# A change to a kernel

A Trainium2 kernel in raw Bass. Each change is traced through the code before it is run; then its result is given, and at the end why.

## The inputs

From the reference program:

~~~python
D_MODEL = 1024
BATCH = 1
SEQ = 512
DEPTH = 1
MIX_WIDTH = D_MODEL
HEAD_DIM = 64
ATT_WIDTH = MIX_WIDTH // 2
ATT_HEADS = ATT_WIDTH // HEAD_DIM
IDX_HEADS = 4
IDX_DIM = HEAD_DIM
TOPK_MAX = 256
Q_BLOCK = 128
ROPE_THETA = 10000.0
INDEXER_SCALE = (IDX_HEADS ** -0.5) * (IDX_DIM ** -0.5)
SSD_WIDTH = MIX_WIDTH - ATT_WIDTH
SSD_HEAD_DIM = 64
SSD_HEADS = SSD_WIDTH // SSD_HEAD_DIM
SSD_GROUPS = 2
D_STATE = 64
CONV_WIDTH = 4
CONV_CH = SSD_WIDTH + 2 * SSD_GROUPS * D_STATE
CHUNK = 128
N_GROUPS_MOE = 4
EXPERTS_PER_GROUP = 4
N_EXPERTS = N_GROUPS_MOE * EXPERTS_PER_GROUP
TOP_K_IN_GROUP = 2
EXPERT_FF = 256
ALPHA = (2 * DEPTH) ** 0.25
BETA = (8 * DEPTH) ** -0.25
LN_EPS = 1e-5
IN_SPLIT_SIZES = (ATT_WIDTH, HEAD_DIM, HEAD_DIM, IDX_HEADS * IDX_DIM, IDX_DIM, IDX_HEADS, SSD_WIDTH, CONV_CH, SSD_HEADS)
IN_WIDTH = sum(IN_SPLIT_SIZES)
IN_SPLIT_POINTS = tuple(int(v) for v in np.cumsum(IN_SPLIT_SIZES)[:-1])
DEPTH_2 = 2
MEM_LEN = 256
RNN_WIDTH = D_MODEL
def setup_inputs(seed=0):
    out = dict(first_inputs(seed))
    for name, value in second_inputs(seed + 1).items():
        if name != "x":
            out[name + "_2"] = value
    return out
def setup_inputs(seed=0):
    import zlib
    import numpy as np
    out = dict(_drawn_inputs(seed))
    spreads = {}
    factors = {'conv_b': 5.777,
     'b_route_group': 18.599,
     'b_route_expert': 8.0,
     'conv_b_2': 6.6,
     'b_rg_2': 200.0,
     'b_ig_2': 64.0,
     'sinks_2': 24.508}
    for name, (base, spread) in spreads.items():
        noise = np.random.default_rng([zlib.crc32(name.encode()), seed]).standard_normal(out[name].shape)
        drawn = base * np.exp(spread * noise) if base else spread * noise
        out[name] = jnp.asarray(drawn.astype(out[name].dtype))
    for name, factor in factors.items():
        out[name] = (out[name] * factor).astype(out[name].dtype)
    return out
~~~

## The kernel

This version passes the check below. Parts that the changes do not touch are left out, as marked.

~~~python
from contextlib import ExitStack
import numpy as np
import concourse.bass as bass
from concourse import mybir
ALU = mybir.AluOpType
ACT = mybir.ActivationFunctionType
F32 = mybir.dt.float32
F32R = mybir.dt.float32r
AX = mybir.AxisListType
P = 128
T = 512
NT = T // P
D = 1024
KD = D // P
HD = 64
# ... lines 16 to 24 left out
LAYERS, MEM = 2, 256
ALPHA2 = 4 ** 0.25
Q_HEADS2, KV_HEADS2, X_HEADS = 16, 2, 4
FF2 = 2816
XR0, GR0, QQ0, KK0, VV0, GRNN0, GATT0 = 0, 1024, 2048, 3072, 3200, 3328, 4352
SLAB, RING = 1024, 3
# ... lines 31 to 33 left out
FF_HALVES = ((0, 12), (12, 10))
L_BASE = N_FIRST + N_EXPERT * EXPERTS
SLABS = L_BASE + LAYERS * N_LAYER
CONSTS = [("ident", 128), ("rot1", 128), ("dup", 128), ("duprot", 128), ("rot2", 128), ("swap", 128),
# ... lines 38 to 50 stand in the diff
              "taps0", "convolved", "activated", "sp_in", "sp_exp", "sp_sum", "sp_log", "sp_done",
# ... lines 52 to 58 stand in the diff
    eye = np.eye(P, dtype=np.float32)
    c["ident"] = eye
    rot1, rot2, dup, swap = (np.zeros((P, P), np.float32) for _ in range(4))
# ... lines 62 to 88 left out
    turned = (np.arange(P) % HD < 16)[:, None]
# ... lines 90 to 92 left out
def build(nc, A, out):
    KB = 1024
    top = [(nc.sbuf_base + 63) // 64 * 64]
    def place(name, shape, dtype=F32, offset=None):
        size = 4 * int(np.prod(shape[1:]))
        if offset is None:
            offset, top[0] = top[0], (top[0] + size + 63) // 64 * 64
        else:
            offset = arena + offset * KB
        return nc.alloc_sbuf_tensor_at(name, shape, dtype, offset=offset)
    w_raw = place("w_raw", [P, RING, SLAB])
    w_hi = place("w_hi", [P, RING, SLAB], F32R)
    w_lo = place("w_lo", [P, RING, SLAB], F32R)
    res = place("res", [P, NT, D])
    x_hi = place("x_hi", [P, KD, T], F32R)
    x_lo = place("x_lo", [P, KD, T], F32R)
# ... lines 109 to 114 left out
    lam = place("lam", [P, 8, KD])
# ... lines 116 to 124 left out
    vbuf = place("vbuf", [P, 2, T])
# ... lines 126 to 140 left out
    consts = {}
    at = 0
    for name, width in CONSTS:
        consts[name] = const[:, at:at + width]
        at += width
    ident = consts["ident"]
    ps = nc.alloc_psum_tensor("ps", [P, 8, 512], F32)
# ... lines 148 to 173 left out
    qf = place("qf", [P, 8, T], F32, 0)
    kr = place("kr", [P, T], F32, 16)
    ks = place("ks", [P, 2, T], F32, 18)
    vr = place("vr", [P, T], F32, 22)
    vt2 = place("vt2", [P, NT, P], F32, 24)
    sc2 = place("sc2", [P, 2, 2, 256], F32, 26)
    pt2 = place("pt2", [P, 2, 2, 256], F32, 30)
    ot2 = place("ot2", [P, NT, D], F32, 34)
    oh2 = place("oh2", [P, KD, T], F32R, 50)
# ... lines 183 to 188 stand in the diff
    ga = place("ga", [P, KD, T], F32, 66)
    t8 = place("t8", [P, KD, T], F32, 34)
    t4 = place("t4", [P, 4, T], F32, 82)
# ... lines 192 to 194 left out
    mem_h = place("mem_h", [P, KD, MEM], F32R, 8)
    mem_l = place("mem_l", [P, KD, MEM], F32R, 16)
    kc = place("kc", [P, KD, MEM], F32, 24)
    vc = place("vc", [P, 2, D], F32, 32)
    qc = place("qc", [P, KD, T], F32, 40)
# ... lines 200 to 204 left out
    fh = place("fh", [P, 12, T], F32R, 0)
    fl = place("fl", [P, 12, T], F32R, 24)
    fsg = place("fsg", [P, 2, 2, T], F32, 48)
    fhd = place("fhd", [P, 2, T], F32, 56)
# ... lines 209 to 221 left out
    with ExitStack() as ctx:
# ... lines 223 to 229 left out
        hi_done, lo_done, slab_used = sem("hi_done"), sem("lo_done"), sem("slab_used")
# ... lines 231 to 243 left out
        def view(w):
            return w.rearrange("(k p) n -> p k n", p=P)
        def f_pair(v, c0, width=256):
            for h in range(2):
                yield v[:, 4 * h:4 * h + 4, c0:c0 + width]
        def rows(v, ks_, c0=0):
# ... lines 250 to 265 left out
        def expert_down(e):
            v = view(A["w_down"][0][e])
            for h in range(2):
# ... lines 269 to 275 stand in the diff
                yield from f_pair(view(A["w_br_attn_2"][l]), 256 * p)
# ... lines 277 to 284 left out
            for p in range(4):
                yield from f_pair(w, GRNN0 + 256 * p)
# ... lines 287 to 296 stand in the diff
                for p in range(n // 2):
                    yield from f_pair(wi, 128 * c0 + 256 * p)
# ... lines 299 to 301 left out
        def _(sync):
            slab = Count()
            def load(src):
                slot = slab.n % RING
# ... lines 306 to 335 left out
            def low(slot, value):
                pool.wait_ge(hi_done, value)
                pool.tensor_tensor(w_lo[:, slot, :], w_raw[:, slot, :], w_hi[:, slot, :].bitcast(F32),
                                   ALU.subtract).then_inc(lo_done, 1)
# ... lines 340 to 345 left out
        def _(pe):
            slab, phase = Count(), Count()
            used_later = [False]
            def mm(o, a, b, first=True, last=True, inc=None):
                ins = pe.matmul(o, a, b, start=first, stop=last)
                if inc is not None:
                    assert not used_later[0]
                    ins.then_inc(s[inc], 1)
                elif used_later[0]:
                    ins.then_inc(slab_used, 1)
                    used_later[0] = False
                return ins
            def flip(o, a, inc=None):
                n = a.shape[0]
                ins = pe.transpose(o, a, ident[:n, :n])
                if inc is not None:
                    assert not used_later[0]
                    ins.then_inc(s[inc], 1)
                elif used_later[0]:
                    ins.then_inc(slab_used, 1)
                    used_later[0] = False
            def flush():
                if used_later[0]:
                    pe.drain().then_inc(slab_used, 1)
                    used_later[0] = False
            def barrier():
                flush()
                pe.drain().then_inc(arrived, 1)
                pe.wait_ge(go[phase.n % 2], 1)
                pe.drain()
                phase.n += 1
            def take():
                pe.wait_ge(lo_done, slab.at(1))
                slab.n += 1
                return (slab.n - 1) % RING
            def three(o, ah, al, bh, bl, first, last, inc=None):
                mm(o, ah, bh, first, False)
                mm(o, al, bh, False, False)
                return mm(o, ah, bl, False, last, inc)
            def three_t(o, xh, xl, wh, wl, first, last, inc=None):
# ... lines 386 to 415 stand in the diff
                    for k in range(KD):
                        tk, wk = slice(t * P, t * P + P), slice(k * width, k * width + width)
                        three_t(ps[:, bank, t * step:t * step + width], x_hi[:, k, tk], x_lo[:, k, tk],
                                w_hi[:, slot, wk], w_lo[:, slot, wk], k == 0, k == KD - 1,
                                inc if (t == NT - 1 and k == KD - 1) else None)
                used_later[0] = True
            def to_features(src, tiles=NT):
                for k in range(KD):
# ... lines 424 to 432 stand in the diff
                        flip(ps[:, k, t * P:t * P + P], res[:, t, k * P:k * P + P],
                             "transposed" if t == NT - 1 else None)
# ... lines 435 to 531 left out
            for c in range(NT):
# ... lines 533 to 549 left out
                for g in range(S_GROUPS):
                    pe.wait_ge(s["decayed"], 2 * c + g + 1)
                    for h in range(4):
                        q = (g * 4 + h) * HD
                        mm(ps[:, 4, q:q + HD], lm[:, g, h, :], xdt[:, c, q:q + HD],
                           inc="chunk_products" if (h == 3 and g == 1) else None)
            barrier()
            to_features(ot1)
# ... lines 558 to 564 stand in the diff
                    pe.wait_ge(s["silu_done"], 2 * e + 2)
                pair_f((0, 1), x_hi, x_lo, inc="gates_full")
                if e is not None:
                    pe.wait_ge(s["hidden"], 2 * e + 2)
                pair_f((2, 3), x_hi, x_lo, inc="ups_full")
            def down(e):
                flush()
                pe.wait_ge(s["hidden_lo"], 2 * e + 2)
                for half in range(2):
                    slot = take()
                    for t in range(NT):
                        pe.wait_ge(s["downs_free"], 8 * e + (4 * half + t + 1))
                        tk = slice(t * P, t * P + P)
# ... lines 578 to 584 left out
            pe.sem_inc(s["downs_free"], 4)
# ... lines 586 to 589 left out
            slab.leave()
# ... lines 591 to 616 stand in the diff
                    lo, w = max(i - 1, 0) * P, width2(unit)
# ... lines 618 to 621 left out
                def values2(unit, h, j):
                    kv = HD * (unit[1] // 4)
# ... lines 624 to 641 stand in the diff
                barrier()
                for g in range(2):
                    for h in range(2):
                        slot = take()
                        for q in range(4):
# ... lines 647 to 650 left out
                            for kk in range(2):
                                k, col = 4 * h + 2 * blk + kk, (2 * blk + kk) * 256 + c * P
# ... lines 653 to 676 stand in the diff
                    for h in range(2):
# ... lines 678 to 686 left out
                to_features(ot3)
# ... lines 688 to 707 stand in the diff
        def _(act):
            slab, phase = Count(), Count()
            links = [0]
            def link(ins):
                links[0] += 1
                ins.then_inc(s["act_link"], 1)
                act.wait_ge(s["act_link"], links[0])
            def barrier():
                act.drain().then_inc(arrived, 1)
                act.wait_ge(go[phase.n % 2], 1)
# ... lines 718 to 728 stand in the diff
                    act.activation(w_hi[:, n % RING, :], w_raw[:, n % RING, :], ACT.Copy).then_inc(hi_done, 1)
                    slab.n += 1
            def load(*pairs):
                for dst, src in pairs:
                    act.dma_start(dst, src).then_inc(s["params_landed"], 16)
            def high_parts(hi, nt=T, affine=None):
# ... lines 735 to 773 left out
            def softplus(e, x, log, u):
                act.wait_ge(s["sp_in"], 1)
                act.activation(e, x, ACT.Exp, scale=-1.0).then_inc(s["sp_exp"], 1)
                act.wait_ge(s["sp_sum"], 1)
                act.activation(log, u, ACT.Ln).then_inc(s["sp_log"], 1)
            def per_feature(name, l):
                return A[name + "_f"][l]
            def load_norm(g, b, l):
                load((gain[:, 0, :], A[g][l].partition_broadcast(P)), (gain[:, 1, :], A[b][l].partition_broadcast(P)),
                     (gain_f[:, 0, :], per_feature(g, l)), (gain_f[:, 1, :], per_feature(b, l)))
# ... lines 784 to 787 left out
            def norm_high_parts():
                high_parts(x_hi, affine=lambda k: (gain_f[:, 0, k:k + 1], gain_f[:, 1, k:k + 1]))
# ... lines 790 to 866 left out
            high_parts(oh1, affine=lambda k: (1.0, 0.0) if k < 4 else (norm_w[:, k - 4:k - 3], 0.0))
# ... lines 868 to 879 stand in the diff
            act.wait_ge(s["gate_in"], 1)
# ... lines 881 to 899 left out
            barrier()
# ... lines 901 to 937 stand in the diff
                        act.wait_ge(s["products"], 4 * p + c + 1)
                        if p >= 1:
                            act.wait_ge(s["banks_read"], 2 * (p - 1) + c + 1)
                        act.activation(sgm[:, c, :], ps[:, b + c, :], ACT.Sigmoid).then_inc(s["evacuated"], 1)
# ... lines 942 to 968 left out
                for j in range(8):
# ... lines 970 to 972 left out
                    act.activation(vbuf[:, j % 2, :], ps[:, j, :], ACT.Sigmoid, bias=gate_bias[:, 1, j:j + 1])\
                       .then_inc(s["i_done"], 1)
                    if j % 4 == 3:
                        split(1)
# ... lines 977 to 999 stand in the diff
                    for j in (2 * p, 2 * p + 1):
                        act.wait_ge(s["chunk_ready"], j + 1)
                        act.activation(mh[:, j, :], mg[:, j, :], ACT.Copy).then_inc(s["hi_ready"], 1)
                    split(2)
# ... lines 1004 to 1016 stand in the diff
# ... lines 1017 to 1019 left out
                for t in range(2):
# ... lines 1021 to 1060 stand in the diff
        def _(dve):
            phase = Count()
            links = [0]
            def link(ins):
                links[0] += 1
                ins.then_inc(s["dve_link"], 1)
                dve.wait_ge(s["dve_link"], links[0])
            def barrier():
                dve.wait_ge(arrived, 2)
                dve.drain()
                dve.sem_clear(phase_range)
                dve.sem_clear(arrived)
                dve.sem_clear(go[1 - phase.n % 2])
                dve.drain().then_inc(go[phase.n % 2], 1)
                phase.n += 1
                links[0] = 0
            def low_parts(hi, lo, source, nt=T, count=KD):
                for k in range(count):
                    dve.wait_ge(s["hi_ready"], k + 1)
                    dve.tensor_tensor(lo[:, k, 0:nt], source(k), hi[:, k, 0:nt].bitcast(F32), ALU.subtract)\
                       .then_inc(s["lo_ready"], 1)
            def from_banks(nt=T):
                return lambda k: ps[:, k, 0:nt]
# ... lines 1084 to 1164 left out
            def residual_gain(scale=None):
                for t in range(NT):
                    ins = dve.tensor_tensor(res[:, t, :], res[:, t, :], gain[:, 0, :], ALU.mult)
                link(ins)
                for t in range(NT):
                    ins = dve.tensor_tensor(res[:, t, :], res[:, t, :], gain[:, 1, :], ALU.add)
                link(ins)
                if scale is not None:
                    link(dve.tensor_scalar(res[:, :, :], res[:, :, :], scale, None, ALU.mult))
# ... lines 1174 to 1179 left out
                dve.tensor_tensor(rl[:, 0, :], ps[:, j, :], sin, ALU.mult).then_inc(s["banks_read"], 1)
# ... lines 1181 to 1293 left out
            low_parts(oh1, ol1, from_vbuf)
# ... lines 1295 to 1301 stand in the diff
                                   route_b[:, :].unsqueeze(1).broadcast_to([P, NT, 20]), ALU.add))
# ... lines 1303 to 1342 left out
                    dve.tensor_tensor(ehd[:, c, :], esg[:, c, :], ps[:, 2 + c, :], ALU.mult).then_inc(s["hidden"], 1)
# ... lines 1344 to 1347 left out
            def expert_sum(e):
                for half in range(2):
                    for t in range(NT):
# ... lines 1351 to 1353 left out
                        dve.scalar_tensor_tensor(y, ps[:, 4 + t, :], gate, y, ALU.mult, ALU.add)\
                           .then_inc(s["downs_free"], 1)
# ... lines 1356 to 1358 left out
                expert_hidden(e + 1)
# ... lines 1360 to 1387 stand in the diff
                attention(UNITS2, width2, sc2, mask2, HD ** -0.5,
                          lambda unit: heads(ot2[:, unit[0], P * unit[1]:P * unit[1] + P], 2),
# ... lines 1390 to 1396 stand in the diff
                        dve.wait_ge(s["evacuated"], 2 * p + c + 1)
                        dve.wait_ge(s["products"], 4 * p + 2 + c + 1)
                        dve.tensor_tensor(mg[:, 2 * p + c, :], sgm[:, c, :], ps[:, b + 2 + c, :], ALU.mult)\
                           .then_inc(s["banks_read"], 1)
                barrier()
                for j in range(8):
                    dve.wait_ge(s["taps0"], j + 1)
                    for back in (1, 2, 3):
                        ins = dve.scalar_tensor_tensor(xc2[:, j, back:T], t4[:, j % 4, 0:T - back],
# ... lines 1406 to 1408 left out
                    ins.then_inc(s["convolved"], 1)
                low_parts(yh, yl, lambda k: xc2[:, k, :])
                barrier()
                for j in range(8):
                    dve.wait_ge(s["i_done"], j + 1)
                    dve.tensor_tensor(xc2[:, j, :], xc2[:, j, :], vbuf[:, j % 2, :], ALU.mult).then_inc(s["i_used"], 1)
# ... lines 1415 to 1439 stand in the diff
                    for c in range(2):
                        j = 2 * p + c
                        dve.wait_ge(s["evacuated"], j + 1)
# ... lines 1443 to 1445 left out
                        dve.wait_ge(s["banks_read"], j + 1)
                        dve.tensor_tensor(mg[:, j, :], mg[:, j, :], vbuf[:, c, :], ALU.add).then_inc(s["chunk_ready"], 1)
                    for j in (2 * p, 2 * p + 1):
                        dve.wait_ge(s["hi_ready"], j + 1)
                        dve.tensor_tensor(ml[:, j, :], mg[:, j, :], mh[:, j, :].bitcast(F32), ALU.subtract)
# ... lines 1451 to 1461 stand in the diff
                barrier()
                low_parts(oh3, ol3, from_banks())
# ... lines 1464 to 1505 stand in the diff
          "w_ig_2", "w_br_rnn_2", "w_br_attn_2", "sinks_2", "w_out_2", "ln1_g_2", "ln1_b_2",
# ... lines 1507 to 1529 left out
~~~

## The check

Each version is built for the chip and then run in the instruction-level simulator with its race detector on. The run must end, and the outputs must be finite and agree with the reference within bounds. A version can fail by a data race, a semaphore race, a deadlock, NaN or inf, wrong values, a read of memory that it has not written, or a refusal by the build. The simulator fills memory that was never written with NaN and refuses most reads of bytes that still belong to an earlier tile.

## Change 1, to the kernel above

~~~diff
--- before.py
+++ after.py
@@ -38,13 +38,13 @@
           ("tri", 128), ("cmask", 128), ("cmask_t", 128), ("swamask", 256), ("one", 128),
           ("cos1", T), ("sin1", T), ("cos2", T), ("sin2", T)]
 NCONST = sum(n for _, n in CONSTS)
-LAYER_BARRIERS = 20
+LAYER_BARRIERS = 12
 PHASE_SEMS = ("params_landed", "act_link", "dve_link",
               "products",
               "evacuated",
               "banks_read",
               "transposed", "hi_ready", "lo_ready", "chunk_ready",
-              "turned",
+              "small_products", "turned",
               "scores", "scores_read", "maxima", "probs", "sink_exp", "probs_t", "probs_t_copied", "values", "values_read",
               "summed", "variance", "deviation", "normalised",
               "relu", "relu_used", "dt_products",
@@ -52,7 +52,7 @@
               "cumulated", "decay_in", "decays", "tokens_x",
               "cb_products", "decay_masked", "decay_exp", "decayed", "chunk_products", "state_ready",
               "square_sum", "gate_in", "gate_exp",
-              "gates_full", "ups_full", "silu_done", "hidden", "hidden_hi", "hidden_lo", "downs_full", "downs_free",
+              "first_half_summed", "gates_full", "ups_full", "silu_done", "hidden", "hidden_hi", "hidden_lo", "downs_full", "downs_free",
               "r_done", "i_done", "i_used", "tanh_done", "decay_done", "mult2", "mult", "gelu_done")
 def tables():
     c = {}
@@ -183,6 +183,7 @@
     ol2 = place("ol2", [P, KD, T], F32R, 66)
     sgm = place("sgm", [P, 2, T], F32, 82)
     mg = place("mg", [P, KD, T], F32, 0)
+    gg = place("gg", [P, KD, T], F32, 50)
     xc2 = place("xc2", [P, KD, T], F32, 16)
     yh = place("yh", [P, KD, T], F32R, 34)
     yl = place("yl", [P, KD, T], F32R, 50)
@@ -269,7 +270,7 @@
                 yield v[:, :, 512 * h:512 * h + 512]
         def layer_slabs(l):
             w = view(A["w_in_2"][l])
-            for c0 in [*range(QQ0, KK0, 256), KK0]:
+            for c0 in [KK0, *range(QQ0, KK0, 256)]:
                 yield from f_pair(w, c0)
             for p in range(4):
                 yield from f_pair(w, GATT0 + 256 * p)
@@ -287,10 +288,10 @@
                 yield from f_pair(view(A["w_br_rnn_2"][l]), 256 * p)
             yield from rows(view(A["w_out_2"][l]), range(KD))
             for p in range(4):
+                yield from f_pair(view(A["cq_w_2"][l]), 256 * p)
+            for p in range(4):
                 yield from f_pair(view(A["ckv_w_2"][l]), 256 * p)
             yield from rows(view(A["ckv_w_2"][l]), range(KD), D)
-            for p in range(4):
-                yield from f_pair(view(A["cq_w_2"][l]), 256 * p)
             yield from rows(view(A["co_w_2"][l]), range(KD))
             wi, wo = view(A["ffn_wi_2"][l]), view(A["ffn_wo_2"][l])
             for c0, n in FF_HALVES:
@@ -386,30 +387,42 @@
                 mm(o, xh, wh, first, False)
                 mm(o, xh, wl, False, False)
                 return mm(o, xl, wh, False, last, inc)
-            def pair_f(banks, xh, xl, width=256, nt=T, inc="products"):
+            def pair_f(banks, xh, xl, width=256, nt=T, inc="products", follow=False):
                 for h in range(2):
                     slot = take()
                     for c, m in enumerate((P, width - P)):
                         for kk in range(4):
                             k, col, end = 4 * h + kk, kk * width + c * P, kk == 3
+                            if follow and c == 0:
+                                pe.wait_ge(s["lo_ready"], k + 1)
                             ins = three(ps[:m, banks[c], 0:nt], w_hi[:, slot, col:col + m], w_lo[:, slot, col:col + m],
                                         xh[:, k, 0:nt], xl[:, k, 0:nt], k == 0, k == 7,
                                         inc if (h == 1 and end) else None)
                             if h == 0 and end and c == 1:
                                 ins.then_inc(slab_used, 1)
                 used_later[0] = True
-            def rows_t(xh, xl, n, tiles=NT):
-                for k in range(n):
+            def rows_t(xh, xl, n, tiles=NT, norm=True):
+                def part(t, half, k, slot):
+                    tk, wk = slice(t * P, t * P + P), slice(512 * half, 512 * half + 512)
+                    return three_t(ps[:, 2 * t + half, :], xh[:, k, tk], xl[:, k, tk], w_hi[:, slot, wk],
+                                   w_lo[:, slot, wk], k == 0, k == n - 1,
+                                   "products" if (k == n - 1 and half == 1) else None)
+                single = n - RING if norm else n
+                for k in range(single):
                     slot = take()
                     for t in range(tiles):
                         for half in range(2):
-                            tk, wk = slice(t * P, t * P + P), slice(512 * half, 512 * half + 512)
-                            ins = three_t(ps[:, 2 * t + half, :], xh[:, k, tk], xl[:, k, tk],
-                                          w_hi[:, slot, wk], w_lo[:, slot, wk], k == 0, k == n - 1,
-                                          "products" if (k == n - 1 and half == 1) else None)
+                            ins = part(t, half, k, slot)
                     if k < n - 1:
                         ins.then_inc(slab_used, 1)
-                used_later[0] = True
+                used_later[0] = not norm
+                if norm:
+                    slots = [take() for _ in range(RING)]
+                    for t in range(tiles):
+                        for half in range(2):
+                            for i, slot in enumerate(slots):
+                                part(t, half, single + i, slot)
+                    pe.drain().then_inc(slab_used, RING)
             def narrow_t(bank, width, step, inc):
                 slot = take()
                 for t in range(NT):
@@ -424,9 +437,9 @@
                     for t in range(tiles):
                         flip(ps[:, k, t * P:t * P + P], src[:, t, k * P:k * P + P],
                              "transposed" if t == tiles - 1 else None)
-            def normed_to_features():
-                flush()
-                pe.wait_ge(s["summed"], NT)
+            def normed_to_features(banks_in_use=True):
+                if banks_in_use:
+                    pe.wait_ge(s["summed"], NT)
                 for t in range(NT):
                     pe.wait_ge(s["normalised"], t + 1)
                     for k in range(KD):
@@ -558,7 +571,7 @@
             barrier()
             rows_t(oh1, ol1, KD)
             normed_to_features()
-            barrier()
+            pe.wait_ge(s["lo_ready"], KD)
             narrow_t(7, 20, 32, "products")
             def up(e):
                 if e is not None:
@@ -591,26 +604,42 @@
             slab.n += (EXPERTS - 2) * N_EXPERT
             down(EXPERTS - 1)
             barrier()
+            normed_to_features(banks_in_use=False)
             barrier()
             with pe.Fori(0, LAYERS) as l:
                 slab.enter(l * N_LAYER)
                 n0, b0 = slab.n, phase.n
-                to_features(res)
-                barrier()
+                smalls = [0]
+                def small_bank():
+                    n = smalls[0]
+                    smalls[0] += 1
+                    if n >= 2:
+                        pe.wait_ge(s["banks_read"], n - 1)
+                    return ps[:, 6 + n % 2, :]
+                def turn(source, evacuated):
+                    bank = small_bank()
+                    pe.wait_ge(s["evacuated"], evacuated)
+                    mm(bank, consts["rot2"], source, inc="small_products")
+                pair_f((0, 1), x_hi, x_lo)
+                pair_f((2, 3), x_hi, x_lo)
+                flush()
+                turn(kr[:, :], 1)
+                pe.wait_ge(s["evacuated"], 2)
+                bank = small_bank()
+                for t in range(NT):
+                    flip(bank[:, t * P:t * P + P], vr[:, t * P:t * P + P], "small_products" if t == NT - 1 else None)
+                pair_f((4, 5), x_hi, x_lo)
+                flush()
+                bank = small_bank()
+                pe.wait_ge(s["turned"], 1)
+                mm(bank, consts["swap"], ks[:, 0, :], inc="small_products")
                 for p in range(4):
-                    pair_f((2 * p, 2 * p + 1), x_hi, x_lo)
-                pe.wait_ge(s["evacuated"], 2)
-                pair_f((0, 1), x_hi, x_lo)
-                barrier()
-                for c in range(8):
-                    mm(ps[:, c, :], consts["rot2"], qf[:, c, :], inc="products")
-                pe.wait_ge(s["banks_read"], 1)
-                mm(ps[:, 0, :], consts["rot2"], kr[:, :], inc="products")
-                pe.wait_ge(s["banks_read"], 2)
-                for t in range(NT):
-                    flip(ps[:, 1, t * P:t * P + P], vr[:, t * P:t * P + P], "products" if t == NT - 1 else None)
-                pe.wait_ge(s["turned"], 9)
-                mm(ps[:, 2, :], consts["swap"], ks[:, 0, :], inc="products")
+                    if p < 2:
+                        pe.wait_ge(s["evacuated"], 2 * p + 2)
+                        pair_f((2 * p, 2 * p + 1), x_hi, x_lo)
+                        flush()
+                    for c in (2 * p, 2 * p + 1):
+                        turn(qf[:, c, :], 3 + c)
                 barrier()
                 def scores2(u, unit):
                     i, p = unit
@@ -624,18 +653,21 @@
                     return vt2[:, max(unit[0] - 1, 0) + j, kv:kv + HD]
                 attention(UNITS2, width2, sc2, pt2, scores2, values2)
                 barrier()
-                to_features(ot2)
-                barrier()
-                def gated(xh, xl):
+                def gated(xh, xl, follow=False):
                     for p in range(4):
                         b = 4 * (p % 2)
                         if p >= 2:
                             pe.wait_ge(s["evacuated"], 2 * (p - 1))
+                        if follow and p < 2:
+                            pe.wait_ge(s["lo_ready"], b + 2)
                         pair_f((b, b + 1), x_hi, x_lo)
                         if p >= 2:
                             pe.wait_ge(s["banks_read"], 2 * (p - 1))
-                        pair_f((b + 2, b + 3), xh, xl)
-                gated(oh2, ol2)
+                        if follow and p < 2:
+                            pe.wait_ge(s["lo_ready"], b + 4)
+                        pair_f((b + 2, b + 3), xh, xl, follow=follow and p == 0)
+                to_features(ot2)
+                gated(oh2, ol2, follow=True)
                 barrier()
                 for p in range(4):
                     pair_f((2 * p, 2 * p + 1), x_hi, x_lo)
@@ -653,24 +685,22 @@
                                 three(ps[:, j, :], w_hi[:, slot, col:col + P], w_lo[:, slot, col:col + P],
                                       yh[:, k, :], yl[:, k, :], kk == 0, kk == 1, "products" if kk == 1 else None)
                         used_later[0] = True
-                barrier()
                 for p in range(4):
+                    pe.wait_ge(s["i_done"], 2 * p + 2)
                     pair_f((2 * p, 2 * p + 1), x_hi, x_lo)
                 barrier()
                 gated(yh, yl)
                 barrier()
                 rows_t(mh, ml, KD)
                 normed_to_features()
+                for p in range(4):
+                    pair_f((2 * p, 2 * p + 1), x_hi, x_lo, follow=p == 0)
                 barrier()
                 to_features(mt, tiles=2)
-                barrier()
                 for p in range(4):
-                    pair_f((2 * p, 2 * p + 1), mem_h, mem_l, nt=MEM)
+                    pair_f((2 * p, 2 * p + 1), mem_h, mem_l, nt=MEM, follow=p == 0)
                 pe.wait_ge(s["evacuated"], 4)
-                rows_t(mem_h, mem_l, KD, tiles=2)
-                barrier()
-                for p in range(4):
-                    pair_f((2 * p, 2 * p + 1), x_hi, x_lo)
+                rows_t(mem_h, mem_l, KD, tiles=2, norm=False)
                 barrier()
                 def scores3(u, unit):
                     i, p = unit
@@ -688,20 +718,27 @@
                 barrier()
                 rows_t(oh3, ol3, KD)
                 normed_to_features()
-                barrier()
-                for c0, n in FF_HALVES:
+                pairs = 0
+                for half, (c0, n) in enumerate(FF_HALVES):
                     for p in range(n // 2):
-                        b = 4 * (p % 2)
-                        if p >= 2:
-                            pe.wait_ge(s["silu_done"], 2 * (p - 1))
-                        pair_f((b, b + 1), x_hi, x_lo, inc="gates_full")
-                        if p >= 2:
-                            pe.wait_ge(s["hidden"], 2 * (p - 1))
+                        b = 4 * (pairs % 2)
+                        if half and p < 2:
+                            pe.wait_ge(s["first_half_summed"], 2 * p + 1)
+                        elif p >= 2:
+                            pe.wait_ge(s["silu_done"], 2 * (pairs - 1))
+                        pair_f((b, b + 1), x_hi, x_lo, inc="gates_full", follow=pairs == 0)
+                        if half and p < 2:
+                            pe.wait_ge(s["first_half_summed"], 2 * p + 2)
+                        elif p >= 2:
+                            pe.wait_ge(s["hidden"], 2 * (pairs - 1))
                         pair_f((b + 2, b + 3), x_hi, x_lo, inc="ups_full")
+                        pairs += 1
                     flush()
-                    pe.wait_ge(s["hidden_lo"], n)
-                    rows_t(fh, fl, n)
-                    barrier()
+                    pe.wait_ge(s["hidden_lo"], 2 * pairs)
+                    if half:
+                        barrier()
+                    rows_t(fh, fl, n, norm=half == 1)
+                normed_to_features()
                 barrier()
                 assert (slab.n - n0, phase.n - b0) == (N_LAYER, LAYER_BARRIERS), (slab.n - n0, phase.n - b0)
         @block.scalar
@@ -718,11 +755,9 @@
                 act.drain()
                 phase.n += 1
                 links[0] = 0
-            def split(count, end=None):
+            def split(count):
                 for _ in range(count):
                     n = slab.n
-                    if end is not None and n >= end:
-                        return
                     act.wait_ge(raw_landed[n % RING], slab.turns * 16 + 16 * (n // RING + 1))
                     if slab.looped or n >= RING:
                         act.wait_ge(slab_used, slab.at(1 - RING))
@@ -868,12 +903,12 @@
             barrier()
             load_norm("ln1_g", "ln1_b", 0)
             load((route_b[:, :], A["b_route"][0].partition_broadcast(P)))
-            split(7)
+            split(KD - RING)
             deviations()
             act.wait_ge(s["params_landed"], 16 * 5)
+            split(RING)
             norm_high_parts()
-            barrier()
-            act.wait_ge(s["products"], 1)
+            act.wait_ge(s["products"], NT + 1)
             act.activation(rt[:, :, 0:20], ps[:, 7, 0:P].rearrange("p (t n) -> p t n", t=NT)[:, :, 0:20], ACT.Copy)\
                .then_inc(s["evacuated"], 1)
             split(N_FIRST + RING - slab.n)
@@ -901,37 +936,30 @@
             load_norm("ln2_g", "ln2_b", 0)
             deviations()
             act.wait_ge(s["params_landed"], 16 * 4)
+            norm_high_parts()
             barrier()
             with act.Fori(0, LAYERS) as l:
                 slab.enter(l * N_LAYER, l * (N_LAYER // RING))
                 end = slab.n + N_LAYER
+                split(RING)
                 load((taps[:, :, :], per_feature("conv_w_2", l)),
                      (tap_bias[:, :], per_feature("conv_b_2", l)),
                      (gate_bias[:, 0, :], per_feature("b_rg_2", l)),
                      (gate_bias[:, 1, :], per_feature("b_ig_2", l)),
                      (lam[:, 0, :], per_feature("lru_lambda_2", l)),
                      (sink[:, :], A["sinks_2"][l].partition_broadcast(P)))
-                split(RING)
-                high_parts(x_hi)
                 act.wait_ge(s["params_landed"], 16 * 6)
-                barrier()
+                softplus(lam[:, 2, :], lam[:, 1, :], lam[:, 4, :], lam[:, 3, :])
                 for j in range(10):
                     act.wait_ge(s["products"], j + 1)
-                    dst = qf[:, j, :] if j < 8 else (kr[:, :] if j == 8 else vr[:, :])
-                    act.activation(dst, ps[:, j % 8, :], ACT.Copy).then_inc(s["evacuated"], 1)
+                    dst = qf[:, j - 2, :] if j >= 2 else (kr[:, :] if j == 0 else vr[:, :])
+                    act.activation(dst, ps[:, (j % 6), :], ACT.Copy).then_inc(s["evacuated"], 1)
                     if j % 2:
                         split(2)
                 barrier()
-                softplus(lam[:, 2, :], lam[:, 1, :], lam[:, 4, :], lam[:, 3, :])
-                act.wait_ge(s["products"], 10)
-                act.activation(vt2[:, :, :], ps[:, 1, :].rearrange("p (t n) -> p t n", t=NT), ACT.Copy)
-                act.wait_ge(s["products"], 11)
-                act.activation(ks[:, 1, :], ps[:, 2, :], ACT.Copy)
-                barrier()
                 attention(UNITS2, width2, sc2, pt2, sinks=True)
                 barrier()
                 high_parts(oh2)
-                barrier()
                 def gates_of(p):
                     b = 4 * (p % 2)
                     for c in range(2):
@@ -977,23 +1005,23 @@
                 for j in range(8):
                     act.activation(t8[:, j, :], ga[:, j, :], ACT.Tanh, scale=lam[:, 6, j:j + 1])\
                        .then_inc(s["tanh_done"], 1)
+                act.wait_ge(s["tanh_done"], 8)
                 for j in range(8):
                     act.activation(ga[:, j, :], ga[:, j, :], ACT.Exp, scale=lam[:, 7, j:j + 1])\
                        .then_inc(s["decay_done"], 1)
+                split(2)
                 for j in range(8):
                     act.wait_ge(s["mult2"], j + 1)
                     act.activation(t8[:, j, :], t8[:, j, :], ACT.Sqrt).then_inc(s["mult"], 1)
-                barrier()
+                for p in range(4):
+                    for j in (2 * p, 2 * p + 1):
+                        act.wait_ge(s["products"], 16 + j + 1)
+                        act.activation(gg[:, j, :], ps[:, j, :], ACT.Gelu_apprx_tanh).then_inc(s["gelu_done"], 1)
+                    if p:
+                        split(2)
                 for j in range(8):
-                    act.wait_ge(s["products"], j + 1)
-                    if j >= 4:
-                        act.wait_ge(s["chunk_ready"], j - 3)
-                    act.activation(t4[:, j % 4, :], ps[:, j, :], ACT.Gelu_apprx_tanh).then_inc(s["gelu_done"], 1)
-                    if j % 2:
-                        split(2)
-                        for i in (j - 1, j):
-                            act.wait_ge(s["chunk_ready"], i + 1)
-                            act.activation(yh[:, i, :], xc2[:, i, :], ACT.Copy).then_inc(s["hi_ready"], 1)
+                    act.wait_ge(s["chunk_ready"], j + 1)
+                    act.activation(yh[:, j, :], xc2[:, j, :], ACT.Copy).then_inc(s["hi_ready"], 1)
                 barrier()
                 for p in range(4):
                     gates_of(p)
@@ -1004,13 +1032,18 @@
                 barrier()
                 load_norm("ln1_g_2", "ln1_b_2", l)
                 load((mt[:, :, :], A["mem_2"][0].rearrange("(t p) d -> p t d", p=P)))
-                split(8)
+                split(KD - RING)
                 deviations()
                 act.wait_ge(s["params_landed"], 16 * 5)
+                split(RING)
                 norm_high_parts()
+                for j in range(8):
+                    act.wait_ge(s["products"], NT + j + 1)
+                    act.activation(qc[:, j, :], ps[:, j, :], ACT.Copy)
+                    if j % 2:
+                        split(2)
                 barrier()
                 high_parts(mem_h, nt=MEM)
-                barrier()
                 for j in range(8):
                     act.wait_ge(s["products"], j + 1)
                     act.activation(kc[:, j, :], ps[:, j, 0:MEM], ACT.Copy).then_inc(s["evacuated"], 1)
@@ -1021,40 +1054,40 @@
                     act.wait_ge(s["products"], 8 + t + 1)
                     act.activation(vc[:, t, :].rearrange("p (h n) -> p h n", h=2), ps[:, 2 * t:2 * t + 2, :], ACT.Copy)
                 barrier()
-                for j in range(8):
-                    act.wait_ge(s["products"], j + 1)
-                    act.activation(qc[:, j, :], ps[:, j, :], ACT.Copy)
-                    if j % 2:
-                        split(2)
-                barrier()
                 attention(UNITS3, width3, sc3, pt3)
                 barrier()
                 high_parts(oh3)
                 barrier()
                 load_norm("ln2_g_2", "ln2_b_2", l)
-                split(8)
+                split(KD - RING)
                 deviations()
                 act.wait_ge(s["params_landed"], 16 * 4)
+                split(RING)
                 norm_high_parts()
-                barrier()
+                pairs = 0
                 for half, (c0, n) in enumerate(FF_HALVES):
                     for p in range(n // 2):
-                        b = 4 * (p % 2)
+                        b = 4 * (pairs % 2)
                         for c in range(2):
-                            act.wait_ge(s["gates_full"], 2 * p + c + 1)
-                            if p >= 2:
-                                act.wait_ge(s["hidden"], 2 * (p - 2) + c + 1)
-                            act.activation(fsg[:, p % 2, c, :], ps[:, b + c, :], ACT.Silu).then_inc(s["silu_done"], 1)
-                        split(2, end)
+                            act.wait_ge(s["gates_full"], 2 * pairs + c + 1)
+                            if pairs >= 2:
+                                act.wait_ge(s["hidden"], 2 * (pairs - 2) + c + 1)
+                            act.activation(fsg[:, pairs % 2, c, :], ps[:, b + c, :], ACT.Silu)\
+                               .then_inc(s["silu_done"], 1)
+                        split(2)
                         for c in range(2):
-                            act.wait_ge(s["hidden"], 2 * p + c + 1)
+                            act.wait_ge(s["hidden"], 2 * pairs + c + 1)
                             act.activation(fh[:, 2 * p + c, :], fhd[:, c, :], ACT.Copy).then_inc(s["hidden_hi"], 1)
-                        split(2, end)
-                    split(n, end)
-                    barrier()
-                load_norm("ln3_g_2", "ln3_b_2", l)
+                        split(2)
+                        pairs += 1
+                    if half == 0:
+                        load_norm("ln3_g_2", "ln3_b_2", l)
+                        split(n)
+                act.wait_ge(s["params_landed"], 16 * 8)
+                barrier()
+                split(FF_HALVES[1][1] - RING)
                 deviations()
-                act.wait_ge(s["params_landed"], 16 * 4)
+                norm_high_parts()
                 barrier()
                 assert slab.n == end
         @block.vector
@@ -1295,7 +1328,6 @@
             barrier()
             layer_norm(ALPHA1)
             low_parts(x_hi, x_lo, from_vbuf)
-            barrier()
             residual_gain(ALPHA1)
             dve.wait_ge(s["evacuated"], 1)
             link(dve.tensor_tensor(rt[:, :, 0:20], rt[:, :, 0:20],
@@ -1360,28 +1392,34 @@
             expert_sum(EXPERTS - 1)
             barrier()
             layer_norm(1.0, in_banks=False)
-            dve.wait_ge(s["params_landed"], 16 * 4)
-            dve.wait_ge(s["normalised"], NT)
-            residual_gain()
+            low_parts(x_hi, x_lo, from_vbuf)
             barrier()
             with dve.Fori(0, LAYERS) as l:
-                low_parts(x_hi, x_lo, from_banks())
-                barrier()
-                barrier()
+                dve.wait_ge(s["params_landed"], 16 * 6)
                 link(dve.tensor_scalar(lam[:, 0, :], lam[:, 0, :], -1.0, None, ALU.mult))
                 softplus_start(lam[:, 0, :], lam[:, 1, :])
                 softplus_end(lam[:, 0, :], lam[:, 2, :], lam[:, 3, :], lam[:, 4, :], lam[:, 5, :], lam[:, 6, :])
                 link(dve.tensor_scalar(lam[:, 7, :], lam[:, 6, :], -8.0, None, ALU.mult))
                 link(dve.tensor_scalar(lam[:, 6, :], lam[:, 6, :], 8.0, None, ALU.mult))
-                for j in range(9):
-                    raw, dst = (qf[:, j, :], qf[:, j, :]) if j < 8 else (kr[:, :], ks[:, 0, :])
-                    dve.wait_ge(s["products"], j + 1)
-                    dve.tensor_tensor(vbuf[:, 0, :], ps[:, j % 8, :], consts["sin2"], ALU.mult)\
+                turned = [0]
+                def turn(n, raw, dst):
+                    dve.wait_ge(s["small_products"], n + 1)
+                    dve.tensor_tensor(vbuf[:, 0, :], ps[:, 6 + n % 2, :], consts["sin2"], ALU.mult)\
                        .then_inc(s["banks_read"], 1)
                     link(dve.tensor_tensor(vbuf[:, 1, :], raw, consts["cos2"], ALU.mult))
-                    dve.wait_ge(s["banks_read"], j + 1)
+                    dve.wait_ge(s["banks_read"], n + 1)
                     dve.tensor_tensor(dst, vbuf[:, 0, :], vbuf[:, 1, :], ALU.add).then_inc(s["turned"], 1)
-                    dve.wait_ge(s["turned"], j + 1)
+                    turned[0] += 1
+                    dve.wait_ge(s["turned"], turned[0])
+                turn(0, kr[:, :], ks[:, 0, :])
+                dve.wait_ge(s["small_products"], 2)
+                dve.tensor_copy(vt2[:, :, :], ps[:, 7, :].rearrange("p (t n) -> p t n", t=NT))\
+                   .then_inc(s["banks_read"], 1)
+                dve.wait_ge(s["small_products"], 3)
+                dve.tensor_copy(ks[:, 1, :], ps[:, 6, :]).then_inc(s["banks_read"], 1)
+                for c in range(8):
+                    turn(3 + c, qf[:, c, :], qf[:, c, :])
+                residual_gain()
                 barrier()
                 def mask2(unit):
                     return consts["swamask"] if unit[0] else consts["swamask"][:, P:2 * P]
@@ -1390,7 +1428,6 @@
                           lambda unit: sink[:, 2 * unit[1]:2 * unit[1] + 2])
                 barrier()
                 low_parts(oh2, ol2, from_banks())
-                barrier()
                 for p in range(4):
                     b = 4 * (p % 2)
                     for c in range(2):
@@ -1415,25 +1452,25 @@
                 dve.wait_ge(s["i_used"], 8)
                 for j in range(8):
                     dve.wait_ge(s["tanh_done"], j + 1)
-                    link(dve.tensor_scalar(vbuf[:, 0, :], t8[:, j, :], 1.0, None, ALU.add))
-                    link(dve.reciprocal(vbuf[:, 1, :], vbuf[:, 0, :]))
-                    dve.scalar_tensor_tensor(t8[:, j, :], t8[:, j, :], 2.0, vbuf[:, 1, :], ALU.mult, ALU.mult)\
+                    dve.wait_ge(s["decay_done"], j + 1)
+                    if j >= 2:
+                        dve.wait_ge(s["mult2"], j - 1)
+                    link(dve.tensor_tensor(vbuf[:, j % 2, :], ga[:, j, :], ga[:, j, :], ALU.mult))
+                    dve.scalar_tensor_tensor(t8[:, j, :], vbuf[:, j % 2, :], 1.0, t8[:, j, :], ALU.add, ALU.mult)\
                        .then_inc(s["mult2"], 1)
-                    dve.wait_ge(s["mult2"], j + 1)
+                def low(j):
+                    dve.wait_ge(s["hi_ready"], j + 1)
+                    dve.tensor_tensor(yl[:, j, :], xc2[:, j, :], yh[:, j, :].bitcast(F32), ALU.subtract)
                 for j in range(8):
                     dve.wait_ge(s["mult"], j + 1)
                     link(dve.tensor_tensor(xc2[:, j, :], xc2[:, j, :], t8[:, j, :], ALU.mult))
-                    dve.wait_ge(s["decay_done"], j + 1)
                     link(dve.tensor_tensor_scan(t8[:, j, :], ga[:, j, :], xc2[:, j, :], 0.0, ALU.mult, ALU.add))
-                    link(dve.tensor_copy(xc2[:, j, :], t8[:, j, :]))
-                barrier()
-                for j in range(8):
                     dve.wait_ge(s["gelu_done"], j + 1)
-                    dve.tensor_tensor(xc2[:, j, :], xc2[:, j, :], t4[:, j % 4, :], ALU.mult).then_inc(s["chunk_ready"], 1)
-                    if j % 2:
-                        for i in (j - 1, j):
-                            dve.wait_ge(s["hi_ready"], i + 1)
-                            dve.tensor_tensor(yl[:, i, :], xc2[:, i, :], yh[:, i, :].bitcast(F32), ALU.subtract)
+                    dve.tensor_tensor(xc2[:, j, :], t8[:, j, :], gg[:, j, :], ALU.mult).then_inc(s["chunk_ready"], 1)
+                    if j >= 2:
+                        low(j - 2)
+                low(6)
+                low(7)
                 barrier()
                 for p in range(4):
                     b = 4 * (p % 2)
@@ -1451,11 +1488,9 @@
                 barrier()
                 layer_norm(ALPHA2)
                 low_parts(x_hi, x_lo, from_vbuf)
+                residual_gain()
                 barrier()
                 low_parts(mem_h, mem_l, from_banks(MEM), nt=MEM)
-                residual_gain()
-                barrier()
-                barrier()
                 barrier()
                 attention(UNITS3, width3, sc3, lambda unit: None, 256 ** -0.5,
                           lambda unit: heads(ot3[:, unit[0], 512 * unit[1]:512 * unit[1] + 512], 2))
@@ -1464,42 +1499,37 @@
                 barrier()
                 layer_norm(ALPHA2)
                 low_parts(x_hi, x_lo, from_vbuf)
-                barrier()
+                residual_gain()
+                pairs = 0
                 for half, (c0, n) in enumerate(FF_HALVES):
-                    if half == 0:
-                        residual_gain()
                     for p in range(n // 2):
-                        b = 4 * (p % 2)
+                        b = 4 * (pairs % 2)
                         for c in range(2):
-                            j = 2 * p + c
+                            j = 2 * pairs + c
                             dve.wait_ge(s["silu_done"], j + 1)
                             dve.wait_ge(s["ups_full"], j + 1)
-                            if p >= 1:
+                            if pairs >= 1:
                                 dve.wait_ge(s["hidden_hi"], j - 1)
                                 dve.wait_ge(s["hidden_lo"], j - 1)
-                            dve.tensor_tensor(fhd[:, c, :], fsg[:, p % 2, c, :], ps[:, b + 2 + c, :], ALU.mult)\
+                            dve.tensor_tensor(fhd[:, c, :], fsg[:, pairs % 2, c, :], ps[:, b + 2 + c, :], ALU.mult)\
                                .then_inc(s["hidden"], 1)
                         for c in range(2):
-                            j = 2 * p + c
+                            j, chunk = 2 * pairs + c, 2 * p + c
                             dve.wait_ge(s["hidden_hi"], j + 1)
-                            dve.tensor_tensor(fl[:, j, :], fhd[:, c, :], fh[:, j, :].bitcast(F32), ALU.subtract)\
+                            dve.tensor_tensor(fl[:, chunk, :], fhd[:, c, :], fh[:, chunk, :].bitcast(F32), ALU.subtract)\
                                .then_inc(s["hidden_lo"], 1)
+                        pairs += 1
                     if half == 0:
                         for t in range(NT):
-                            dve.wait_ge(s["products"], t + 1)
+                            dve.wait_ge(s["products"], NT + t + 1)
                             y = res[:, t, :].rearrange("p (a b) -> p a b", a=2)
-                            dve.scalar_tensor_tensor(y, y, ALPHA2, ps[:, 2 * t:2 * t + 2, :], ALU.mult, ALU.add)
-                    else:
-                        for t in range(NT):
-                            dve.wait_ge(s["products"], t + 1)
-                            y = res[:, t, :].rearrange("p (a b) -> p a b", a=2)
-                            dve.tensor_tensor(y, y, ps[:, 2 * t:2 * t + 2, :], ALU.add)
-                    barrier()
-                layer_norm(1.0, in_banks=False)
-                dve.wait_ge(s["params_landed"], 16 * 4)
-                dve.wait_ge(s["normalised"], NT)
-                residual_gain()
-                barrier()
+                            dve.scalar_tensor_tensor(y, y, ALPHA2, ps[:, 2 * t:2 * t + 2, :], ALU.mult, ALU.add)\
+                               .then_inc(s["first_half_summed"], 1)
+                barrier()
+                layer_norm(1.0)
+                low_parts(x_hi, x_lo, from_vbuf)
+                barrier()
+            residual_gain()
             dve.drain().then_inc(finished, 1)
 _PLAIN = ["x", "w_in", "dt_bias", "a_log", "d_skip", "w_out", "ln1_g", "ln1_b",
           "w_gate", "w_up", "w_down", "ln2_g", "ln2_b", "mem_2", "w_in_2", "w_rg_2",
~~~

### Trace

1. The hunks in order.
- `LAYER_BARRIERS` goes 20 to 12, and two phase semaphores are added, `small_products` and `first_half_summed`.
- `gg` is placed at 50 KiB.
- The slab order changes: `KK0` first, cq before ckv.
- `pair_f` gains `follow`. `rows_t` gains a tail of RING slabs, tile by tile. `normed_to_features` loses its flush.
- The router and the MoE tail lose a barrier or gain a transpose.
- QKV uses banks 0-5 for projections and 6-7 for rotations.
- The branch gates, recurrence, ln1/cq, memory and FFN phases are merged.
- ACT and DVE are rewritten to match, with a new formula for the recurrence multiplier.

2. Barrier count. The visible PE barriers in the layer follow QKV, attention, first gates, convolution, gelu, second gates, cq, memory, cross attention and oh3, then stand before the last down product and at the end. That makes 12 if the left-out lines hold the one after cross attention. ACT and DVE give the same sequence, partly through left-out lines. Twelve is even, so `go[phase.n % 2]` keeps its parity over `Fori`.

3. QKV banks. ACT evacuates j=0 to `kr`, j=1 to `vr`, and j=2..9 to `qf[j-2]`, from bank j%6. PE fills (0,1), (2,3), (4,5), then (0,1) after `evacuated` 2 and (2,3) after 4, so reuse is covered. Small n=0 uses bank 6, n=1 bank 7, and n=2 bank 6 after `banks_read` 1. n=3 takes bank 7 after 2, and n=10 bank 6 after 9. DVE increments `banks_read` once each for `kr`, `vt2`, `ks[1]` and the eight turns, so the numbers agree. `swap` waits for `turned` 1, which is `ks[0]`. Each `turn` waits for its `link`, `banks_read` and `turned`, closing the vbuf read-after-write and reuse hazards.

4. Could QKV starve for slabs? ACT starts with 3 slabs and adds 2 after each odd j. Slabs 3,4 need 0,1 used; slab 1's count rides on the first matmul of slab 2, already split. Slabs 5,6 need 2,3: slab 2 is counted on `pair_f`'s last h == 0 matmul and slab 3 by `flush()`, both before `turn`. ACT's softplus needs `params_landed`, `sp_in` and `sp_sum`; DVE reaches `sp_in` from the same parameters, and `sp_sum` after ACT's own `sp_exp`. No cycle appears.

5. `follow`. In the ln2 phase bank 0 is rewritten at k=0 after `lo_ready` 1, so ACT's read of bank 0 is done. Bank 1 is written after k=0..3, hence `lo_ready` 4; other banks come after 8. In `gated`, where DVE also reads banks, p=0 waits for 2 then 4, and p=1 for 6 then 8. `narrow_t` on bank 7 waits for `lo_ready` KD. The Trainium skill's bank-by-bank guarding rule for PSUM is met.

6. `rows_t`. For n=8, five slabs are consumed singly and counted, three are taken together, and a drain adds 3. ACT has 3 ahead and splits 5, the last needing slab 4 used, which is counted. `split(RING)` then needs the drain. Each bank still starts at k=0, and `products` comes tile by tile. The PSUM accumulation rule is that two groups open at once in one bank and quadrant must not both use `first_mm`, and here each bank has exactly one group.

7. Recurrence start. PE waits for `i_done` 2p+2 before overwriting banks 2p, 2p+1. The last gate slab's use is uncounted at that wait. Could ACT block on it first? `split(1)` comes after j=3 and j=7, while the p=0 wait needs only j=1. PE's first gelu matmul then counts that slab. The later `split(2)` plus three more restores the former eight slabs.

8. Multiplier. With a = exp(-x) and t = tanh(x), 1-a² = t(1+a²), exactly what `(vbuf + 1) * t8` gives. Exp overwrites `ga` only after `tanh_done` 8. DVE waits for `decay_done`, and vbuf reuse is guarded by `mult2` j-1.

9. `gg` at 50..66 shares bytes with `yl`. ACT writes `gg[j]` after `products` 16+j+1; PE completes matmuls in order, so all readers of the old `yl` are finished. DVE reads `gg[j]` before `chunk_ready` j+1; `yl[j]` waits for `hi_ready` j+1, which follows it. `yh[j]` covers `t8[j]`, also last read before `chunk_ready`. For j=7 the same chain holds, by `low(7)`.

10. cq and memory. `products` NT+1..NT+8 serve `qc`, now written at 40..56 before `mt` is transposed. Does `mt` overlap `qc`? The placement of `mt` is left out, as are `mh` and `ml`, so no collision is shown. `mh` and `ml` are finished by PE order before `qc` is written. In the memory phase banks 0-3 are reused after `evacuated` 4, and counts 8+t+1 match.

11. FFN slabs. The halves take 36 and 30, total 66. ACT supplies 3 + 24 + 12 + 20 + 7 = 66. Its `split(12)` reaches slab 38, needing 35, whose use is counted at the first half-1 matmul. PE waits there for `first_half_summed` 1, which needs `products` NT+1 and DVE, and in `take()` for slab 36, which needs slab 33, already counted. No cycle.

12. FFN banks. Half 1 begins at pairs=6, b=0: gates after sum 1, ups after 2. Pair 7 uses banks 4-7 after 3 and 4. Pair 8 waits for `silu_done` and `hidden` 14, which cover pair 6. `fh` is rewritten only after pair 6's `gates_full`, behind half 0's down product on PE. `hidden_lo` waits are 12 and 22.

13. Norm parameters. The ln3 load overwrites `gain` after ACT has seen the last half-0 `hidden`, which follows DVE's linked `residual_gain` and ACT's own `gain_f` reads. `params_landed` 8 is awaited before the barrier. `residual_gain()` for ln3 runs in the next QKV phase or after the loop, with that barrier before it; no QKV work reads `res`.

14. Everything visible closes. The riskiest new access is `gg` over `yl`, closed by `dve.wait_ge(s["hi_ready"], j + 1)` in `low`. The residual risk is the left-out placement of `mt` and the left-out splits. The forecast is a pass.

Verdict before the run: it passes the check (chance of passing: 80 in 100).

### Result

The version passed the check.

## Why change 1 passed

A near version failed with a data race:

~~~text
PsumBankConflict: PSUM bank conflict (core 0): Activation READ(ps) and the earlier PE WRITE(ps) both use PSUM bank 7, partitions 0-31, and nothing orders them: the earlier instruction is PE instruction #1163 and engine Activation is only synchronized with PE instructions through #1148.
Prior Instruction I-3067 :  PE Matmult out=[dt.float32@ps_set+3584:[[4096, 128], [1, 20]]] in=[dt.float32r@w_hi_50_set+80:[[3072, 128], [1, 20]], dt.float32r@x_lo_54_set+2048:[[4096, 128], [1, 128]]] start_tensor_calc=False stop_tensor_calc=False tile_size=(128, 128) tile_position=(0, 0) 
[cut]
~~~

From that version to this one:

~~~diff
--- before.py
+++ after.py
@@ -424,10 +424,8 @@
                                 part(t, half, single + i, slot)
                     pe.drain().then_inc(slab_used, RING)
-            def narrow_t(bank, width, step, inc, follow=False):
+            def narrow_t(bank, width, step, inc):
                 slot = take()
                 for t in range(NT):
                     for k in range(KD):
-                        if follow and t == 0:
-                            pe.wait_ge(s["lo_ready"], k + 1)
                         tk, wk = slice(t * P, t * P + P), slice(k * width, k * width + width)
                         three_t(ps[:, bank, t * step:t * step + width], x_hi[:, k, tk], x_lo[:, k, tk],
@@ -574,5 +572,6 @@
             rows_t(oh1, ol1, KD)
             normed_to_features()
-            narrow_t(7, 20, 32, "products", follow=True)
+            pe.wait_ge(s["lo_ready"], KD)
+            narrow_t(7, 20, 32, "products")
             def up(e):
                 if e is not None:
@@ -665,4 +664,6 @@
                         if p >= 2:
                             pe.wait_ge(s["banks_read"], 2 * (p - 1))
+                        if follow and p < 2:
+                            pe.wait_ge(s["lo_ready"], b + 4)
                         pair_f((b + 2, b + 3), xh, xl, follow=follow and p == 0)
                 to_features(ot2)
~~~

The riskiest spot is matmul output entering PSUM banks that the preceding normalisation or transposition still has being read. In the router, `narrow_t(7, 20, 32, "products")` writes bank 7. The printed `pe.wait_ge(s["lo_ready"], KD)` holds it until DVE's eighth low part, which itself waits for `hi_ready` 8, so ACT's high-part read of bank 7 is over.

The near version waited `k + 1` inside `narrow_t`. That orders the operand `x_lo[:, k]`, but not the output bank, which every k writes. Its message shows this: output offset 3584 is 7 × 512, and `w_hi` offset 80 (4 × 20) with `x_lo` offset 2048 (4 × 512) is k = 4, t = 0. Such a matmul needs only `lo_ready` 5. The Activation read is likely the k = 7 high part; the message does not name it, and the body of `high_parts` is left out.

The same difference stands in `gated`. For p = 0 the second pair writes banks 2 and 3, and `pe.wait_ge(s["lo_ready"], b + 4)` waits for 4. Without it, only 2 is certain when bank 2 is first written (not run separately).

The rule of one engine per bank at a time comes from the message and the Trainium skill's PSUM page, which counts bank and 32-partition quadrant.

On a chip. No chip run of this version is shown, and a pass in the simulator leaves that open.

The trace in hindsight. The forecast was right. Step 5 decided it: it names `lo_ready` KD for bank 7, and 2 then 4 for p = 0 in `gated`; of these the near version lacked KD and 4, and already had 2. Step 14 calls `gg` over `yl` the riskiest access; the near run points to bank reuse instead, though the `gg` chain in step 9 does hold.

Steps 2 and 10 rested partly on left-out lines: barriers, and the places of `mt`, `mh` and `ml`. Step 5 also leans on the left-out body of `high_parts`. The pass settles, for the simulator, the doubts over `mt` and the left-out splits.

To carry over. When a barrier is replaced by per-chunk waits, check the output PSUM bank as well as the operand: the wait must cover the last read of the bank being written, not just the chunk being consumed.
